# A change to a kernel

A Trainium2 kernel in raw Bass. Each change is traced through the code before it is run; then its result is given, and at the end why.

## The inputs

From the reference program:

~~~python
D_MODEL = 2048
BATCH = 1
SEQ = 128
DEPTH = 1
DEC_BATCH = 1
DEC_SEQ = 256
PAST_LEN = 128
GRID_W = 64
D_MIX = D_MODEL
GLA_WIDTH = D_MIX // 2
GLA_HEADS = 4
GLA_DV = GLA_WIDTH // GLA_HEADS
GLA_DK = GLA_DV // 2
GLA_KDIM = GLA_HEADS * GLA_DK
GLA_RANK = 16
GLA_TAU = 16.0
GLA_CHUNK = 64
HY_WIDTH = D_MIX - GLA_WIDTH
HY_ORDER = 2
HY_SHORT = 3
HY_BANDS = 16
HY_PE_DIM = 1 + 2 * HY_BANDS
HY_FILTER_HIDDEN = 64
HY_TARGET = 1e-2
HY_FAST_PCT = 0.3
HY_SLOW_PCT = 1.5
N_GROUPS = 4
EXP_PER_GROUP = 4
N_EXPERTS = N_GROUPS * EXP_PER_GROUP
TOP_K_IN_GROUP = 2
D_EXPERT = D_MODEL // 4
N_IN_COLS = 2 * GLA_KDIM + 2 * GLA_WIDTH + 2 * GLA_RANK + (HY_ORDER + 1) * HY_WIDTH
EPS = 1e-6
kernel_name = 'hybrid_gla_hyena_hmoe_diffusion_step'
~~~

The reference program's inputs, by name, type and shape:

~~~text
x_prompt: float32 [1, 128, 2048]
x_sample: float32 [1, 256, 2048]
c: float32 [1, 2048]
state_gla_fwd: float32 [1, 1, 4, 128, 256]
state_gla_bwd: float32 [1, 1, 4, 128, 256]
c_ctx: float32 [2048]
w_ada: float32 [1, 2048, 12288]
b_ada: float32 [1, 12288]
g_pre_mix: float32 [1, 2048]
g_post_mix: float32 [1, 2048]
g_pre_ffn: float32 [1, 2048]
g_post_ffn: float32 [1, 2048]
w_in: float32 [1, 2048, 6176]
w_dec_f: float32 [1, 16, 512]
b_dec_f: float32 [1, 512]
w_dec_b: float32 [1, 16, 512]
b_dec_b: float32 [1, 512]
g_gla: float32 [1, 256]
hy_conv_w: float32 [1, 3, 3072]
hy_conv_b: float32 [1, 3072]
hy_w1: float32 [1, 33, 64]
hy_b1: float32 [1, 64]
hy_w2: float32 [1, 64, 64]
hy_b2: float32 [1, 64]
hy_w3: float32 [1, 64, 4096]
hy_freq: float32 [1, 64]
hy_bias: float32 [1, 2, 1024]
g_hy: float32 [1, 1024]
w_out: float32 [1, 2048, 2048]
w_router_grp: float32 [1, 2048, 4]
b_router_grp: float32 [1, 4]
w_router_exp: float32 [1, 2048, 16]
b_router_exp: float32 [1, 16]
w_exp_gate: float32 [1, 16, 2048, 512]
w_exp_up: float32 [1, 16, 2048, 512]
w_exp_down: float32 [1, 16, 512, 2048]
~~~

## The kernel

This version passes the check below. Parts that the changes do not touch are left out, as marked.

~~~python
import math
from contextlib import ExitStack
import numpy as np
import concourse.bass as bass
from concourse import mybir
F32 = mybir.dt.float32
I32 = mybir.dt.int32
ALU = mybir.AluOpType
ACT = mybir.ActivationFunctionType
AX = mybir.AxisListType
P = 128
D = 2048
KT = D // P
SEQ, DEC = 128, 256
NT = (SEQ + DEC) // P
TOK = NT * P
COND = [0, 1, 1]
HEADS, DK, DV, CHUNK = 4, 128, 256, 64
NCH = TOK // CHUNK
# ... lines 20 to 23 left out
BANDS, HID = 16, 64
PE_DIM = 1 + 2 * BANDS
NG, EPG = 4, 4
NE = NG * EPG
DE = 512
EPS = 1e-6
NCOL = 512
COL_Q, COL_K, COL_V, COL_G = 0, 512, 1024, 2048
COL_LR, COL_HY = 3072, 3104
SLOT = 4096
# ... lines 34 to 41 stand in the diff
PI_SAFE = 3.1415925
TILES = [[0], [1, 2]]
NROW = 6
COS, SIN, COS_ODD, SIN_ODD, BACK = 0, 1, 2, 3, 4
NTAB = 10
def shape_constants():
    ident = np.eye(P, dtype=np.float32)
    tri = np.triu(np.ones((P, P), np.float32), 1)
    sel = np.zeros((P, 2, P), np.float32)
    for j in range(4):
        for c in range(2):
            sel[32 * j + c, c] = 1
    total = np.zeros((P, 32), np.float32)
    for j in range(4):
        total[32 * j + np.arange(NG + NE), np.arange(NG + NE)] = 1
    rows = np.concatenate([np.arange(BLK) - BLK, BLK * np.arange(MAXB + 2), BLK * np.arange(TOK // BLK) + 0.5,
                           np.full(MAXB + 1, TOK / P)])
    rows[BLK + MAXB + 2] = -0.5
    tokens = np.arange(P)[:, None] + P * np.arange(NT)[None, :] - TOK
    base = np.concatenate([ident, tri, sel.reshape(P, 2 * P), total, np.tile(rows, (P, 1)), tokens], 1).astype(np.float32)
# ... lines 62 to 83 left out
N_ROWS = BLK + MAXB + 2 + TOK // BLK + MAXB + 1
class Engine:
    def __init__(self, eng, step_sem):
        self.e, self.step, self.n, self.last = eng, step_sem, {}, None
    def op(self, ins, sem=None):
        sem = self.step if sem is None else sem
        ins.then_inc(sem, 1)
        self.n[sem.name] = self.n.get(sem.name, 0) + 1
        self.last = (sem, self.n[sem.name])
    def sync(self):
        self.e.wait_ge(*self.last)
ARENA = 26112
MIX = 6144
AT_ARENA = RING * SLOT
AT_HT = AT_ARENA + ARENA
AT_MOD = AT_HT + KT * TOK
AT_GAIN = AT_MOD + 6 * NCOL
MEM = AT_GAIN + 4 * NCOL
MOE_SLOTS = [0, SLOT, 2 * SLOT, 20480, 30720, 12288, 16384, 34816, 38912]
LOADS_A_EXPERT = 6
def build(nc, T):
    ctx = ExitStack()
    with ctx:
        def sb(name, shape, dt=F32):
            return ctx.enter_context(nc.sbuf_tensor("s_" + name, shape, dt))
        sems = {}
        def S(name):
            if name not in sems:
                sems[name] = ctx.enter_context(nc.semaphore(name))
            return sems[name]
        mem = sb("mem", [P, MEM])
# ... lines 115 to 117 left out
        mod = mem[:, AT_MOD:AT_GAIN].rearrange("p (q n) -> p q n", q=6)
        gain = mem[:, AT_GAIN:MEM].rearrange("p (q n) -> p q n", q=4)
        base = sb("base", [P, 4 * P + 32 + N_ROWS + NT])
        masks = sb("masks", [P, 2, P], I32)
        ones = sb("ones", [P, P])
        reset = sb("reset", [P, TOK])
        attm = sb("attm", [P, 2, 2, P])
        sT = sb("sT", [P, KT, 32])
        modT = sb("modT", [P, 2, 2, KT])
        colA = sb("colA", [P, 50])
        colB = sb("colB", [P, 96])
        hdn = sb("hdn", [P, TOK])
# ... lines 130 to 142 stand in the diff
        at_row = 4 * P + 32
        pos_row = base[:, at_row:at_row + BLK]
        blk_row = base[:, at_row + BLK:at_row + BLK + MAXB + 2]
        over_row = base[:, at_row + BLK + MAXB + 2:at_row + BLK + MAXB + 2 + TOK // BLK]
        none_row = base[:, at_row + N_ROWS - MAXB - 1:at_row + N_ROWS]
        tok_less = base[:, at_row + N_ROWS:at_row + N_ROWS + NT]
        ps = ctx.enter_context(nc.psum_tensor("ps", [P, 8, NCOL], F32))
        def region(start, *shape, rows=P):
            n = int(np.prod(shape))
            assert start + n <= ARENA, (start, n)
            v = arena[0:rows, start:start + n]
# ... lines 154 to 157 left out
            return v.rearrange(f"p ({' '.join(names)}) -> p {' '.join(names)}", **sizes)
        x_sb = region(2 * MIX, NT, D)
        y_sb = region(3 * MIX, NT, D)
        h_tm = region(0, NT, D)
        w1s = region(24576, HID, rows=PE_DIM)
# ... lines 163 to 193 left out
        def at(start, *shape, rows=P):
            v = mem[0:rows, start:start + int(np.prod(shape))]
            names = "abc"[:len(shape)]
            return v.rearrange(f"p ({' '.join(names)}) -> p {' '.join(names)}", **dict(zip(names, shape)))
        wr = at(AT_GAIN, KT, 32)
        br = mem[:, AT_GAIN + 512:AT_GAIN + 512 + NG + NE]
        rt_at = [AT_GAIN + 544]
        rT = region(23040, TOK)
        def small(*shape):
            v = at(rt_at[0], *shape)
            rt_at[0] += int(np.prod(shape))
            assert rt_at[0] <= MEM
            return v
        r_log, r_ex, r_grp = small(NT, NG + NE), small(2, NT, 4), small(NT, 4)
        r_t4, r_pri, r_oh = small(NT, 4), small(NT, 4), small(2, NT, 4)
        r_top, r_t1, r_pg, r_m2 = small(NT), small(NT), small(NT), small(NT)
        r_one, r_pair, r_slot = small(2, NT, NE), small(NT, NE), small(NT, NE)
        r_nb, r_end, r_first, r_cmp = small(NE), small(NE), small(NE), small(NE, TOK // BLK)
        r_sl, r_n, r_pos = small(2 * NT), small(2 * NT), small(2 * NT)
        r_step, r_blk, r_tok = small(2 * NT, MAXB + 2), small(2 * NT, MAXB + 1), small(2 * NT, BLK)
# ... lines 214 to 219 stand in the diff
            return mem[:, MOE_SLOTS[i]:MOE_SLOTS[i] + SLOT].rearrange("p (k n) -> p k n", k=8 if j < 4 else 2)
        hgT = at(43008, KT, BLK)
        heT = at(43008 + KT * BLK, 4, BLK)
        hg = at(AT_MOD, D, rows=BLK)
        he = at(AT_MOD + D, DE, rows=BLK)
        sg = at(AT_GAIN + 512, DE, rows=BLK)
# ... lines 226 to 233 stand in the diff
        uses, used = {}, {b: [] for b in range(8)}
        def nth_read(reader, key):
            names = used[uses[key][0]]
            return sum(reader in uses[k][1] for k in names[:uses[key][2]])
        def wait_read(eng, reader, key):
            eng.wait_ge(S(f"free_{reader}{uses[key][0]}"), nth_read(reader, key))
        def take(pe, bank, key, readers=("dve",)):
            assert key not in uses, key
            if used[bank]:
                for r in uses[used[bank][-1]][1]:
                    wait_read(pe, r, used[bank][-1])
            uses[key] = (bank, readers, len(used[bank]) + 1)
            used[bank].append(key)
        def filled(key):
            return S(f"full{uses[key][0]}")
        def read(eng, key):
            bank, _, nth = uses[key]
            eng.wait_ge(S(f"full{bank}"), nth)
            return bank
        def freed(reader, key):
            return S(f"free_{reader}{uses[key][0]}")
# ... lines 255 to 264 left out
        def slot_done(ins, key=None):
# ... lines 266 to 269 left out
            else:
                ins.then_inc(filled(key), 1)
# ... lines 272 to 278 left out
        ADA_BANK = 6
        ADA_KEYS = ["ada0", "ada1", "ada2", "ada3", "ada4", "ada5"]
        CHUNKS, PIECES = 16, 4
# ... lines 282 to 289 left out
        def piece_src(n):
            q, a, b = chunk_place(n // PIECES)
            rows = n % PIECES * 4 * P
# ... lines 293 to 309 left out
        def _(pe):
            mm, tr = nc.tensor.matmul, nc.tensor.transpose
            pe.wait_ge(S("in_base"), 16)
            pe.wait_ge(S("in_rowsA"), 16 * 6)
            take(pe, 5, "colA")
            tr(ps[:, 5, 0:50], rowsA, ident[0:50, 0:50]).then_inc(filled("colA"), 1)
            pe.wait_ge(S("in_rowsB"), 32)
            take(pe, 4, "colB")
            tr(ps[:, 4, 0:96], rowsB, ident[0:96, 0:96]).then_inc(filled("colB"), 1)
            pe.wait_ge(S("in_mlp"), 16 * 9)
            take(pe, 3, "hid1")
            mm(ps[0:HID, 3, 0:TOK], w1s, pe_sb, start=True, stop=True).then_inc(filled("hid1"), 1)
            def ada_sum(m):
                q, a, b = chunk_place(m)
                key, bank = chunk_key(m), 7
                take(pe, bank, key)
                pe.wait_ge(S("chunk_ready"), m + 1)
                for c in range(2):
                    for j in range(2):
                        r = 32 * (2 * a + j)
                        mi = mm(ps[r:r + 32, bank, b * 256:(b + 1) * 256], one_col[:, c, :],
                                chunk_sums(m)[:, c, j * 256:(j + 1) * 256], start=(c == 0), stop=(c == 1),
                                skip_group_check=True)
                mi.then_inc(filled(key), 1)
            ada_at = [0]
            def ada_step():
# ... lines 336 to 338 left out
                for n in range(8):
                    bank, j = ADA_BANK + n // 4, n % 4
# ... lines 341 to 345 left out
                    if k == KT - 1 and n == 3:
                        m.then_inc(filled(key), 1)
                slot_done(m, key if k == KT - 1 else None)
            def x_turn(kt):
# ... lines 350 to 352 left out
                m.then_inc(filled(f"xT{kt}"), 1)
            pe.wait_ge(S("sT_ready"), 2)
            for k in range(KT):
                ada_step()
                if k == KT - 8:
                    pe.wait_ge(S("hid_ready"), 1)
                    take(pe, 3, "hid2")
                    mm(ps[:, 3, 0:TOK], w2s, ftmp[0:HID, 1, :], start=True, stop=True).then_inc(filled("hid2"), 1)
# ... lines 361 to 364 left out
            def mod_columns(q, bank):
# ... lines 366 to 368 left out
                m.then_inc(filled(f"modT{q}"), 1)
# ... lines 370 to 373 left out
            def project_half(key, kind, w, col0, kh, readers=("act",), between=None, banks=(0, 1, 2, 3),
# ... lines 375 to 377 left out
                for m_ in range(n):
# ... lines 379 to 383 left out
                    for k in range(8):
# ... lines 385 to 393 left out
                        if k == 7 and (m_ < n - 1 or kh == 0):
                            if kh == 1:
                                m.then_inc(filled(bk), 1)
# ... lines 397 to 411 left out
            for k in range(KT):
                j = k % 4
                m = mm(ps[32 * j:32 * j + 32, 4, 0:TOK], wlr[:, k, :], hT[:, k, :], start=(k < 4), stop=(k >= KT - 4),
                       skip_group_check=True)
            m.then_inc(filled("lr"), 1)
            wait_read(pe, "act", "lr")
            pe.wait_ge(S("in_dec"), 128)
            for d in range(2):
                for h in range(HEADS):
                    take(pe, 4 + h % 2, f"la{d}{h}", ("act", "dve"))
                    mm(ps[:, 4 + h % 2, 0:TOK], wdec[:, d, h * DK:(h + 1) * DK], lrT,
                       start=True, stop=True).then_inc(filled(f"la{d}{h}"), 1)
# ... lines 424 to 426 left out
            for d in range(2):
                pe.wait_ge(S("ks_ready"), d + 1)
                for t in range(NT):
# ... lines 430 to 432 left out
                    m.then_inc(filled(f"ks{d}{t}"), 1)
            project("g0", "tm", w_in, COL_G)
            def gla_updates(h):
                wait_read(pe, "act", "ks12")
                wait_read(pe, "act", "v1_2")
                for i in range(5):
                    for d in range(2):
# ... lines 440 to 444 left out
                        m.then_inc(filled(f"upd{h}{i}{d}"), 1)
                    if i < 4:
                        yield
            def gla_scores(h, t):
# ... lines 449 to 452 left out
                m.then_inc(filled(f"att{h}{t}"), 1)
            def gla_output(h, t):
# ... lines 455 to 464 left out
                for d, c in inter:
                    r = CHUNK * (c % 2)
                    m = mm(ps[r:r + CHUNK, o, 0:DV], Pb[d][:, h, c * CHUNK:(c + 1) * CHUNK],
                           Sst[:, d, STATE_IN[d][c], :], start=False, stop=(d, c) == inter[-1],
                           skip_group_check=True)
                m.then_inc(filled(f"o{h}{t}"), 1)
# ... lines 471 to 479 left out
            def hy_turn(hb, part, banks=(2, 3, 2)):
                for t in range(NT):
                    if t == 0:
                        wait_read(pe, "dve", f"hy{hb}{part}_3")
                    key, bank = f"zx{hb}{part}{t}", banks[t]
# ... lines 485 to 488 left out
                    m.then_inc(filled(key), 1)
                    yield
            def transform(src, table, key, bank, readers):
                take(pe, bank, key, readers)
                mm(ps[:, bank, :], dft[:, table, :], src, start=True, stop=True).then_inc(filled(key), 1)
            def filter_taps(ho):
# ... lines 495 to 497 left out
                for t in range(NT):
                    for d in range(2):
                        half, key = slice(HID * d, HID * (d + 1)), f"f{ho}{t}{d}"
                        take(pe, (7, 4, 5, 6, 7, 4)[2 * t + d], key)
                        mm(ps[:, uses[key][0], :], hdn[half, t * P:(t + 1) * P], w3[half, :], start=True,
                           stop=True).then_inc(filled(key), 1)
            def filter_norms(ho):
                pe.wait_ge(S("absf_ready"), NT * (ho + 1))
                for s, tiles in enumerate(TILES):
# ... lines 507 to 509 left out
                    m.then_inc(filled(f"norm{ho}{s}"), 1)
# ... lines 511 to 526 left out
            def conv_back(ho):
                for t in range(NT):
# ... lines 529 to 533 left out
                    m.then_inc(filled(f"c{ho}{t}"), 1)
# ... lines 535 to 561 left out
            def turn_y(g, banks):
                pe.wait_ge(*((S("ygla_ready"), NT * HEADS), (S("yhy_ready"), NT))[g])
                for kt in range(8):
                    bank = banks[kt % 2]
# ... lines 566 to 571 left out
                    m.then_inc(filled(f"yT{g}{kt}"), 1)
# ... lines 573 to 591 left out
            def turn_h2(t):
                pe.wait_ge(S("x2_scaled"), t + 1)
                for g in range(4):
                    key, bank = f"h2T{t}{g}", (0, 1, 2, 4)[g]
# ... lines 596 to 599 left out
                    m.then_inc(filled(key), 1)
            def route(t):
# ... lines 602 to 611 left out
                if t == NT - 1:
                    m.then_inc(filled("routerT"), 1)
# ... lines 614 to 619 left out
            def turn_back(t):
                for g in range(4):
                    key, bank = f"h2{t}{g}", (0, 1, 2, 4)[g]
# ... lines 623 to 625 left out
                    m.then_inc(filled(key), 1)
# ... lines 627 to 629 left out
            for t in range(NT):
                m = mm(ps[:, 6, t * 32:t * 32 + 32], rT[:, t * P:(t + 1) * P], total, start=True, stop=True,
                       skip_group_check=True)
            m.then_inc(filled("router"), 1)
# ... lines 634 to 644 left out
            m.then_inc(filled("rank"), 1)
            def turn_rows():
                for i in range(2):
                    for q in range(8):
                        k = 8 * i + q
                        m = tr(ps[:, 2 + i, q * BLK:(q + 1) * BLK], hg[:, k:D:KT], ident[0:BLK, 0:BLK])
                    m.then_inc(S("x_turns"), 1)
            def choose_rows(i):
                last = used[2 + i][-1]
                for r in uses[last][1]:
                    wait_read(pe, r, last)
                for q in range(8):
                    k = 8 * i + q
                    for t in range(NT):
                        m = mm(ps[:, 2 + i, q * BLK:(q + 1) * BLK], h_tm[:, t, k:D:KT], r_here[:, t, :], start=(t == 0),
                               stop=(t == NT - 1), skip_group_check=True)
# ... lines 661 to 664 left out
            choose_rows(0)
            pe.wait_ge(S("slots_ready"), 1)
            take(pe, 7, "index")
            mm(ps[0:BLK, 7, 0:MAXB + 1], ones[:, 0:BLK], none_row, start=True, stop=False)
            for i in range(2 * NT):
# ... lines 670 to 675 stand in the diff
                pe.sem_inc(S(f"used{j}"), 1)
            def weights_in(e, j):
                i = LOADS_A_EXPERT * e + j
                pe.wait_ge(S(f"w{i % len(MOE_SLOTS)}"), 16 * (i // len(MOE_SLOTS) + 1))
            def expert_block(e, b):
                pe.wait_ge(S("he_ready"), b + 1)
                pe.wait_ge(S("x_turned"), b * 2 + 2)
                for kh in range(2):
                    for which in range(2):
                        weights_in(e, 2 * kh + which)
                    for k in range(8):
                        for which in range(2):
                            half = slice(BLK * which, BLK * (which + 1))
                            m = mm(ps[half, 0, :], hgT[:, kh * 8 + k, :], weights(e, 2 * kh + which)[:, k, :],
                                   start=(kh + k == 0), stop=(kh * 8 + k == KT - 1), skip_group_check=True)
# ... lines 691 to 693 left out
                pe.nop(nofuse=True)
                turn_rows()
                pe.wait_ge(S("he_ready"), b + 2)
                pe.nop(nofuse=True)
                for q in range(4):
                    m = tr(ps[:, 1, q * BLK:(q + 1) * BLK], he[:, q:DE:4], ident[0:BLK, 0:BLK])
# ... lines 700 to 703 left out
                for kh in range(2):
                    weights_in(e, 4 + kh)
                    for k in range(2):
                        for n in range(4):
                            half = slice(BLK * (n % 2), BLK * (n % 2 + 1))
                            m = mm(ps[half, 4 + n // 2, :], heT[:, 2 * kh + k, :],
                                   weights(e, 4 + kh)[:, k, n * NCOL:(n + 1) * NCOL],
                                   start=(kh + k == 0), stop=(kh + k == 2), skip_group_check=True)
                    m.then_inc(S(f"used{4 + kh}"), 1)
            first = 0
            for e in range(NE):
                end = pe.value_load(tab_i[0:1, e:e + 1], min_val=1, max_val=MAXB)
# ... lines 716 to 730 stand in the diff
            sp.dma_start(rowsA[16:32, :], T["c"][0].rearrange("(k p) -> k p", p=P)).then_inc(S("in_rowsA"), 16)
            sp.dma_start(rowsA[32:40, :], T["g_hy"][0].rearrange("(k p) -> k p", p=P)).then_inc(S("in_rowsA"), 16)
            sp.dma_start(rowsA[40:42, :], T["g_gla"][0].rearrange("(k p) -> k p", p=P)).then_inc(S("in_rowsA"), 16)
            sp.dma_start(rowsA[42:46, :], T["b_dec_f"][0].rearrange("(k p) -> k p", p=P)).then_inc(S("in_rowsA"), 16)
            sp.dma_start(rowsA[46:50, :], T["b_dec_b"][0].rearrange("(k p) -> k p", p=P)).then_inc(S("in_rowsA"), 16)
            sp.dma_start(base[:, :], T["k_base"]).then_inc(S("in_base"), 16)
            pieces = [0]
            def load_piece():
                n = pieces[0]
                pieces[0] += 1
                if n < 2:
                    sp.wait_ge(*released[max(i for i in range(KT) if loads[i][0] == 2)])
                else:
                    sp.wait_ge(S("piece_used"), n - 1)
                v = piece_view(n).rearrange("p k (j c) -> p k j c", j=2)
                for j in range(2):
                    sp.dma_start(v[:, :, j, :], piece_src(n)[:, :, j, :]).then_inc(S(f"piece{n % 2}"), 16)
            for i, (slot, src) in enumerate(loads):
                before = [n for n in range(i) if loads[n][0] == slot]
                if before:
                    sp.wait_ge(*released[before[-1]])
# ... lines 752 to 754 left out
                sp.dma_start(v, src).then_inc(S(f"ring{slot}"), 16)
# ... lines 756 to 758 left out
            def load_weights(e, j):
# ... lines 760 to 764 left out
                sp.dma_start(weights(e, j), w).then_inc(S(f"w{i}"), 16)
            for s in range(RING):
                if s < 2:
                    sp.wait_ge(*released[max(i for i in range(len(loads)) if loads[i][0] == s)])
                else:
                    sp.wait_ge(S("piece_used"), CHUNKS * PIECES)
                load_weights(0, s)
            wait_read(sp, "dve", "c32")
            load_weights(0, 3)
            sp.wait_ge(S("x2_ready"), NT)
            load_weights(0, 4)
            for t in range(NT):
                wait_read(sp, "act", f"h2{t}3")
                sp.dma_start(h_dram[t * P:(t + 1) * P, :], h_tm[:, t, :]).then_inc(S("h_stored"), 16)
            sp.wait_ge(filled("router"), uses["router"][2])
            load_weights(1, 1)
            load_weights(1, 2)
            sp.wait_ge(S("h_stored"), 16 * NT)
            sp.wait_ge(S("x_turns"), 3)
            load_weights(0, 5)
            load_weights(1, 0)
            sp.wait_ge(S("tables_ready"), 1)
            for e in range(NE):
                done = sp.value_load(tab_i[0:1, e:e + 1], min_val=1, max_val=MAXB)
                for j in range(LOADS_A_EXPERT):
                    later = LOADS_A_EXPERT * e + j + len(MOE_SLOTS)
                    if later < LOADS_A_EXPERT * NE:
# ... lines 792 to 801 stand in the diff
            g.op(nc.gpsimd.memset(sT[:, :, :], 0.0), S("sT_zero"))
            g.op(nc.gpsimd.memset(mod[:, :, :], 0.0), S("rows_zero"))
            g.op(nc.gpsimd.memset(gain[:, :, :], 0.0), S("rows_zero"))
            g.op(nc.gpsimd.memset(wdec, 0.0), S("wdec_zero"))
            g.op(nc.gpsimd.memset(ones[:, :], 1.0))
# ... lines 807 to 810 left out
            g.op(nc.gpsimd.memset(attm[:, :, :, :], 0.0))
# ... lines 812 to 815 left out
            bias = T["b_ada"][0].rearrange("(q j n) -> j q n", j=4, n=NCOL)
            for c in range(2):
                pool.dma_start(mod[c:P:32, :, :], bias).then_inc(S("in_rows"), 16)
            for i, name in enumerate(("g_pre_mix", "g_post_mix", "g_pre_ffn", "g_post_ffn")):
# ... lines 820 to 837 left out
            for h in range(HEADS):
                if h == 0:
                    pool.wait_ge(S("ks_ready"), 2)
                else:
                    wait_read(pool, "dve", f"o{h - 1}2")
                for d, name in enumerate(("state_gla_fwd", "state_gla_bwd")):
                    pool.dma_start(Sst[:, d, 2, :], T[name][0, 0, h]).then_inc(S("in_s0"), 16)
                wait_read(pool, "dve", f"upd{h}11")
# ... lines 846 to 853 stand in the diff
            pool.dma_start(dft, T["k_dft"].rearrange("p (i m) -> p i m", m=P)).then_inc(S("in_dft"), 16)
            for hb in range(2):
                for o in range(2):
                    ho = 2 * hb + o
                    cols = slice(hb * HALF, (hb + 1) * HALF)
# ... lines 859 to 866 left out
            for c in range(2):
                pool.dma_start(gate_dram[c].rearrange("(j n) -> j n", j=4), mod[c:P:32, 2, :]
                               ).then_inc(S("gate_rows"), 16)
            wait_read(pool, "dve", "c32")
            for t in range(NT):
                pool.dma_start(x_sb[:, t, :], x_rows[t]).then_inc(S("in_x_again"), 16)
            pool.wait_ge(S("gate_rows"), 32)
            wait_read(pool, "act", "yT17")
            for t in range(NT):
                pool.dma_start(y_sb[:, t, :], gate_dram[COND[t]:COND[t] + 1, :].broadcast_to([P, D])
# ... lines 877 to 881 left out
            pool.dma_start(wr[:, :, 0:NG], wrg.rearrange("(k p) n -> p k n", p=P)).then_inc(S("in_router"), 16)
            pool.dma_start(wr[:, :, NG:NG + NE], wre.rearrange("(k p) n -> p k n", p=P)).then_inc(S("in_router"), 16)
            pool.dma_start(br[:, 0:NG], T["b_router_grp"].broadcast_to([P, NG])).then_inc(S("in_router"), 16)
            pool.dma_start(br[:, NG:NG + NE], T["b_router_exp"].broadcast_to([P, NE])).then_inc(S("in_router"), 16)
            pool.wait_ge(S("h_stored"), 16 * NT)
# ... lines 887 to 893 stand in the diff
                nc.gpsimd.tensor_copy(idx_now[:, :], idx_i[:, bass.ds(b, 1)]).then_inc(S("idx_in"), 1)
                pool.wait_ge(S("idx_in"), b)
                pool.nop(nofuse=True)
                pool.indirect_dma_start(out=hg, out_offset=None, in_=h_dram,
                                        in_offset=bass.IndirectOffsetOnAxis(ap=idx_now[:, :], axis=0),
                                        bounds_check=TOK - 1, oob_is_err=False).then_inc(S("x_gathered"), 16)
            def gather_y(index, tiles):
                for t in tiles:
                    for r in range(2):
# ... lines 903 to 909 stand in the diff
            pool.wait_ge(S("in_gate"), 16 * NT)
            stored = pool.value_load(tab_i[0:1, NE:NE + 1], min_val=NE - 1, max_val=MAXB - 1)
# ... lines 912 to 929 stand in the diff
            A = nc.scalar.activation
            def load(dst, src, sem):
                act.dma_start(dst, src).then_inc(S(sem), 16)
            load(rowsB[0:72, :], T["hy_conv_w"][0].rearrange("j (m p) -> (j m) p", p=P), "in_rowsB")
            load(rowsB[72:96, :], T["hy_conv_b"][0].rearrange("(m p) -> m p", p=P), "in_rowsB")
# ... lines 935 to 940 left out
            for t in range(NT):
                load(x_sb[:, t, :], x_rows[t], "in_x")
            wait_read(act, "dve", "colA")
            act.wait_ge(S("sT_zero"), 1)
            for c in range(2):
                a.op(A(sT[:, :, c], colA[:, 16 * c:16 * c + 16], ACT.Silu), S("sT_ready"))
            act.wait_ge(S("sin_arg"), 1)
            a.op(A(ftmp[0:HID, 1, :], ftmp[0:HID, 0, :], ACT.Sin), S("hid_ready"))
            def squares(src, junk, col):
                a.sync()
                a.op(A(junk, src, ACT.Square, accum_out=stat[:, col:col + 1]))
# ... lines 952 to 998 left out
            def gate_rows(i, t):
                copy_out(f"g{i}_{t}", gtm[:, t, i * NCOL:(i + 1) * NCOL], ACT.Silu)
# ... lines 1001 to 1087 left out
            for nb in range(4):
                for t in range(NT):
# ... lines 1090 to 1095 left out
                    a.op(A(h_tm[:, t, nb * NCOL:(nb + 1) * NCOL], ps[:, b, :], ACT.Square,
                           accum_out=stat[:, c:c + 1]), freed("act", key))
# ... lines 1098 to 1101 left out
            b = read(act, "routerT")
            a.op(A(rT, ps[:, b, 0:TOK], ACT.Copy), freed("act", "routerT"))
            def h_rows(t):
                for g in range(4):
                    b = read(act, f"h2{t}{g}")
                    a.op(A(h_tm[:, t, g * NCOL:(g + 1) * NCOL], ps[:, b, :], ACT.Copy), freed("act", f"h2{t}{g}"))
            h_rows(0)
            act.wait_ge(S("exp_arg"), 1)
            a.op(A(r_ex.rearrange("p a t e -> p (a t e)"), r_ex.rearrange("p a t e -> p (a t e)"), ACT.Exp), S("exp_done"))
            h_rows(1)
            h_rows(2)
            def turned(value):
                for i in range(2):
                    act.wait_ge(S("x_turns"), value + i)
                    A(hgT[:, 8 * i:8 * i + 8, :].rearrange("p k s -> p (k s)"), ps[:, 2 + i, :],
# ... lines 1117 to 1148 stand in the diff
        def _(dve):
            v = Engine(dve, S("dve_step"))
            ve = nc.vector
            rms_n = [0]
            def inverse_roots(col, n):
                rms_n[0] += 1
                dve.wait_ge(S("rms"), rms_n[0])
                v.op(ve.reciprocal(stat[:, col:col + n], stat[:, col:col + n]))
                v.sync()
            v.op(ve.memset(stat[:, 62:63], EPS), S("eps_ready"))
            b = read(dve, "colA")
            v.op(ve.tensor_copy(colA[:, :], ps[:, b, 0:50]), freed("dve", "colA"))
            b = read(dve, "colB")
            v.op(ve.tensor_copy(colB[:, :], ps[:, b, 0:96]), freed("dve", "colB"))
            def sine_argument(key, bcol, n_rows):
                b = read(dve, key)
                u, n = ftmp[0:n_rows, 0, :], ftmp[0:n_rows, 1, :]
                v.op(ve.tensor_scalar(u, ps[0:n_rows, b, 0:TOK], fcol[0:n_rows, bcol:bcol + 1], fcol[0:n_rows, 2:3],
                                      ALU.add, ALU.mult),
                     freed("dve", key))
# ... lines 1169 to 1202 left out
            def ada_steps():
                for m in range(CHUNKS):
                    before = [i for i in range(m) if SUMS_AT[i] == SUMS_AT[m]]
                    if before:
                        bank, _, nth = uses[chunk_key(before[-1])]
                        dve.wait_ge(S(f"full{bank}"), nth)
                    for i in range(PIECES):
                        n = PIECES * m + i
                        dve.wait_ge(S(f"piece{n % 2}"), 32 * (n // 2 + 1))
                        for k in range(4):
                            for c in range(2):
# ... lines 1214 to 1216 left out
                                else:
                                    if c == 0:
                                        v.sync()
                                    last = (k == 3 and c == 1)
# ... lines 1221 to 1259 left out
            LAST = (CHUNK - 1, 0)
            chunks = lambda x: x.rearrange("p h (c s) -> p (h c) s", s=CHUNK)
            for d in range(2):
# ... lines 1263 to 1269 left out
                last = chunks(Bb[d])[:, :, LAST[d]:LAST[d] + 1].to_broadcast([P, HEADS * NCH, CHUNK])
# ... lines 1271 to 1296 left out
            def state_updates(h):
                for i in range(5):
# ... lines 1299 to 1302 left out
                    for d in range(2):
                        c, old, new = SCAN[d][i]
                        key = f"upd{h}{i}{d}"
                        upd, sem = ps[:, read(dve, key), 0:DV], freed("dve", key)
# ... lines 1307 to 1357 left out
            def filter_sums(ho, meanwhile):
# ... lines 1359 to 1372 left out
                dve.wait_ge(filled(f"norm{ho}1"), uses[f"norm{ho}1"][2])
# ... lines 1374 to 1487 left out
            def weigh_rows(nb, t):
                js = slice(nb * NCOL, (nb + 1) * NCOL)
# ... lines 1490 to 1532 left out
            def step(ins, sem=None):
                v.op(ins, sem)
                v.sync()
# ... lines 1536 to 1582 left out
            step(ve.scalar_tensor_tensor(out=r_slot, in0=r_first.unsqueeze(1).to_broadcast([P, NT, NE]), scalar=float(BLK),
                                         in1=rank, op0=ALU.mult, op1=ALU.add), freed("dve", "rank"))
# ... lines 1585 to 1587 left out
            step(ve.tensor_reduce(r_sl, r_one.rearrange("p r t e -> p (r t) e"), AX.X, ALU.add))
            for i in range(2 * NT):
                v.op(ve.tensor_scalar(r_tok[:, i, :], pos_row, r_sl[:, i:i + 1], float(-BLK), ALU.subtract, ALU.is_equal))
            v.sync()
            v.op(ve.tensor_tensor(r_here, r_tok[:, 0:NT, :], r_tok[:, NT:2 * NT, :], ALU.add), S("first_rows"))
            for i in range(2 * NT):
                v.op(ve.tensor_scalar(r_step[:, i, :], blk_row, r_sl[:, i:i + 1], None, ALU.is_le, ALU.add,
                                      accum_out=r_n[:, i:i + 1]))
            v.sync()
            v.op(ve.tensor_tensor(r_blk, r_step[:, :, 0:MAXB + 1], r_step[:, :, 1:MAXB + 2], ALU.subtract))
            step(ve.scalar_tensor_tensor(out=r_pos, in0=r_n, scalar=-float(BLK), in1=r_sl, op0=ALU.mult, op1=ALU.add))
            for i in range(2 * NT):
                v.op(ve.tensor_scalar(r_tok[:, i, :], pos_row, r_pos[:, i:i + 1], tok_less[:, i % NT:i % NT + 1],
                                      ALU.is_equal, ALU.mult), S("slots_ready") if i == 2 * NT - 1 else None)
# ... lines 1602 to 1654 stand in the diff
        "w_router_grp", "b_router_grp", "w_router_exp", "b_router_exp", "w_exp_gate", "w_exp_up", "w_exp_down"]
_OUTS = [("y_prompt", (1, SEQ, D)), ("y_sample", (1, DEC, D)), ("new_fwd", (1, 1, HEADS, DK, DV)),
         ("new_bwd", (1, 1, HEADS, DK, DV))]
def kernel(**inputs):
    import concourse.bacc as bacc
    from concourse.bass_utils import run_bass_kernel_spmd
# ... lines 1661 to 1663 left out
    T = {name: nc.dram_tensor("in_" + name, a.shape, mybir.dt.from_np(a.dtype), kind="ExternalInput").ap()
         for name, a in arrays.items()}
    for name, shape in _OUTS:
        T[name] = nc.dram_tensor("out_" + name, shape, F32, kind="ExternalOutput").ap()
# ... lines 1668 to 1670 left out
~~~

## The check

Each version is built for the chip and then run in the instruction-level simulator with its race detector on. The run must end, and the outputs must be finite and agree with the reference within bounds. A version can fail by a data race, a semaphore race, a deadlock, NaN or inf, wrong values, a read of memory that it has not written, or a refusal by the build. The simulator fills memory that was never written with NaN and refuses most reads of bytes that still belong to an earlier tile.

## Change 1, to the kernel above

~~~diff
--- before.py
+++ after.py
@@ -34,8 +34,8 @@
 RING = 3
 BLK = 64
 MAXB = NE + (2 * TOK - 2) // BLK
-Y_ROWS = NE * BLK + 3 * DEC
-NO_ROW = 4096
+Y_ROWS = (NE - 1) * BLK + 3 * DEC
+ORDER = (1, 2, 0)
 MAGIC = 1.5 * 2.0 ** 23
 TWO_PI_HI = 6.28125
 TWO_PI_LO = 2 * math.pi - TWO_PI_HI
@@ -130,13 +130,11 @@
         stat = sb("stat", [P, 64])
         decs = sb("decs", [P, 2, HEADS, NCH])
         one_col = sb("one_col", [P, 2, 32])
-        slot_i = sb("slot_i", [P, 2, NT], I32)
         wpair = sb("wpair", [P, 2, NT])
         tab_i = sb("tab_i", [P, NE + 1], I32)
         idx_i = sb("idx_i", [BLK, MAXB + 1], I32)
         idx_now = sb("idx_now", [BLK, 1], I32)
         early_i = sb("early_i", [P, 2 * NT], I32)
-        late_i = sb("late_i", [P, 2 * NT], I32)
         ident, tri = base[:, 0:P], base[:, P:2 * P]
         sel = base[:, 2 * P:4 * P].rearrange("p (c m) -> p c m", c=2)
         total = base[:, 4 * P:4 * P + 32]
@@ -214,6 +212,9 @@
         r_sel = at(rt_at[0], NT, EPG * NG)
         small(NT * EPG * NG)
         r_here = small(NT, BLK)
+        r_share, r_row = small(2 * NT), small(2 * NT)
+        r_last = at(AT_GAIN, 2 * NT, BLK)
+        scat = attm.rearrange("p a b c -> p (a b c)")[:, 0:NT * P].rearrange("p (t n) -> p t n", t=NT)
         junk = region(25600, DV)
         def weights(e, j):
             i = (LOADS_A_EXPERT * e + j) % len(MOE_SLOTS)
@@ -226,8 +227,10 @@
         ysl = at(AT_GAIN + 1024, 2, NCOL)
         yga_at = [MOE_SLOTS[i] + o for i in (6, 7, 8) for o in (0, D)]
         yga = [[at(yga_at[2 * t + r], D) for r in range(2)] for t in range(NT)]
+        gate_sb = [at(MOE_SLOTS[0] + c * D, 4, NCOL) for c in range(2)]
+        ysq = at(MOE_SLOTS[1], 4, NCOL)
         h_dram = nc.dram_tensor("h_rows", [TOK, D], F32).ap()
-        y_dram = nc.dram_tensor("y_slots", [Y_ROWS, D], F32).ap()
+        y_dram = nc.dram_tensor("y_slots", [Y_ROWS + 1, D], F32).ap()
         gate_dram = nc.dram_tensor("gate_rows", [2, D], F32).ap()
         x_rows = [T["x_prompt"][0], T["x_sample"][0, 0:P], T["x_sample"][0, P:2 * P]]
         out_rows = [T["y_prompt"][0], T["y_sample"][0, 0:P], T["y_sample"][0, P:2 * P]]
@@ -670,6 +673,13 @@
                 m = mm(ps[0:BLK, 7, 0:MAXB + 1], r_tok[:, i, :], r_blk[:, i, :], start=False, stop=(i == 2 * NT - 1))
             m.then_inc(filled("index"), 1)
             choose_rows(1)
+            pe.wait_ge(S("last_rows"), 1)
+            take(pe, 6, "scatter", ("act",))
+            for t in range(NT):
+                for c in range(2):
+                    m = mm(ps[BLK * c:BLK * (c + 1), 6, t * P:(t + 1) * P], r_last[:, t, :], ident[:, :],
+                           start=True, stop=True, skip_group_check=True)
+            m.then_inc(filled("scatter"), 1)
             pe.wait_ge(S("tables_ready"), 1)
             nblk = pe.value_load(tab_i[0:1, NE - 1:NE], min_val=NE, max_val=MAXB)
             for j in range(LOADS_A_EXPERT):
@@ -716,15 +726,40 @@
                 with pe.Fori(first, end) as b:
                     expert_block(e, b)
                 first = end
+            def gate_rows(c):
+                for j in range(4):
+                    m = mm(ps[:, j, :], sel[32 * j:32 * j + 2, c, :], mod[32 * j:32 * j + 2, 5, :], start=True, stop=True)
+                m.then_inc(S("gates_up"), 1)
+            def stored_rows(t, bank, js):
+                for j in js:
+                    mm(ps[:, bank + j, :], ident[:, :], yga[t][0][:, j * NCOL:(j + 1) * NCOL], start=True, stop=False)
+            def kept_rows(t, bank):
+                for j in range(4):
+                    half = slice(BLK * (j % 2), BLK * (j % 2 + 1))
+                    m = mm(ps[:, bank + j, :], scat[half, t, :], ysl[half, j // 2, :], start=False, stop=True)
+                m.then_inc(S("rows_up"), 1)
+            wait_read(pe, "act", "scatter")
+            pe.wait_ge(S("x_turned"), nblk * 2 + 2)
+            pe.nop(nofuse=True)
+            gate_rows(1)
+            pe.wait_ge(S("pairs_joined"), 1)
+            stored_rows(ORDER[0], 4, (2, 3))
             pe.wait_ge(S("y_read_act"), nblk + 1)
             pe.wait_ge(S("y_read_dve"), nblk + 1)
             pe.nop(nofuse=True)
-            for c in range(2):
-                for j in range(4):
-                    key = f"gate1{j}{c}"
-                    take(pe, 4 * c + j, key)
-                    mm(ps[:, 4 * c + j, :], sel[32 * j:32 * j + 2, c, :], mod[32 * j:32 * j + 2, 5, :],
-                       start=True, stop=True).then_inc(filled(key), 1)
+            stored_rows(ORDER[0], 4, (0, 1))
+            pe.wait_ge(S("gates_kept"), 1)
+            gate_rows(0)
+            kept_rows(ORDER[0], 4)
+            pe.wait_ge(S("gates_kept"), 2)
+            pe.wait_ge(S("pairs_joined"), 2)
+            stored_rows(ORDER[1], 0, range(4))
+            kept_rows(ORDER[1], 0)
+            pe.wait_ge(S("pairs_joined"), 3)
+            pe.wait_ge(S("rows_gated"), 1)
+            pe.wait_ge(S("rows_squared"), 1)
+            stored_rows(ORDER[2], 4, range(4))
+            kept_rows(ORDER[2], 4)
         @block.sync
         def _(sp):
             sp.dma_start(rowsA[0:16, :], T["c_ctx"].rearrange("(k p) -> k p", p=P)).then_inc(S("in_rowsA"), 16)
@@ -792,10 +827,14 @@
                         sp.wait_ge(S(f"used{j}"), done + 1)
                         sp.nop(nofuse=True)
                         load_weights(*divmod(later, LOADS_A_EXPERT))
-            for t in range(NT):
-                sp.wait_ge(S("out_ready"), t + 1)
+            for n, t in enumerate(ORDER[:2]):
+                sp.wait_ge(S("out_ready"), n + 1)
                 sp.dma_start(out_rows[t], yga[t][0]).then_inc(S("out_done"), 16)
-            sp.wait_ge(S("out_done"), 16 * NT)
+            for half in range(2):
+                c = slice(half * (D // 2), (half + 1) * (D // 2))
+                sp.wait_ge(S("out_ready"), half + 3)
+                sp.dma_start(out_rows[ORDER[2]][:, c], yga[ORDER[2]][0][:, c]).then_inc(S("out_done"), 16)
+            sp.wait_ge(S("out_done"), 16 * (NT + 1))
         @block.gpsimd
         def _(pool):
             g = Engine(pool, S("pool_step"))
@@ -846,8 +885,11 @@
                 for d, name in enumerate(("new_fwd", "new_bwd")):
                     pool.dma_start(T[name][0, 0, h], Sst[:, d, 1, :]).then_inc(S("state_out"), 16)
             for i in range(3):
-                rows = slice((NE * BLK) + i * DEC, (NE * BLK) + (i + 1) * DEC)
+                rows = slice((NE - 1) * BLK + i * DEC, (NE - 1) * BLK + (i + 1) * DEC)
                 pool.dma_start(y_dram[rows, :], T["x_sample"][0]).then_inc(S("y_filled"), 16)
+            pool.wait_ge(S("in_base"), 16)
+            pool.dma_start(y_dram[Y_ROWS:Y_ROWS + 1, :].rearrange("o (r n) -> (o r) n", r=8), base[2:10, 2 * P:4 * P]
+                           ).then_inc(S("y_filled"), 16)
             wait_read(pool, "dve", "o32")
             wait_read(pool, "act", "o32")
             pool.dma_start(decay, T["k_decay"][:, :, 0:HALF]).then_inc(S("in_decay"), 16)
@@ -887,7 +929,6 @@
             pool.wait_ge(S("tables_ready"), 1)
             wait_read(pool, "dve", "index")
             nblk = pool.value_load(tab_i[0:1, NE - 1:NE], min_val=NE, max_val=MAXB)
-            last = pool.value_load(tab_i[0:1, NE - 2:NE - 1], min_val=1, max_val=MAXB - 1)
             def fetch(b):
                 pool.wait_ge(S("x_turns"), b * 2 + 1)
                 pool.nop(nofuse=True)
@@ -903,7 +944,7 @@
                         i = r * NT + t
                         pool.indirect_dma_start(out=yga[t][r], out_offset=None, in_=y_dram,
                                                 in_offset=bass.IndirectOffsetOnAxis(ap=index[:, i:i + 1], axis=0),
-                                                bounds_check=Y_ROWS - 1, oob_is_err=False
+                                                bounds_check=Y_ROWS, oob_is_err=False
                                                 ).then_inc(S(f"y_gathered{t}{r}"), 16)
             with pool.Fori(1, nblk) as b:
                 fetch(b)
@@ -912,18 +953,12 @@
             pool.wait_ge(S("x_gathered"), stored * 16)
             pool.nop(nofuse=True)
             pool.dma_start(gate_dram[1:2, 0:1], gate_dram[0:1, 0:1]).then_inc(S("x_gathered"), 16)
-            pool.wait_ge(S("y_stored"), last * 32 + 1)
+            pool.wait_ge(S("y_stored"), stored * 32 + 1)
             pool.nop(nofuse=True)
             pool.wait_ge(S("slots_split"), 1)
-            i = LOADS_A_EXPERT * NE - 1
+            i = LOADS_A_EXPERT * NE - 2
             pool.wait_ge(S(f"w{i % len(MOE_SLOTS)}"), 16 * (i // len(MOE_SLOTS) + 1))
-            gather_y(early_i, range(1))
-            for r in range(2):
-                pool.wait_ge(S(f"y_gathered0{r}"), 16)
-            pool.wait_ge(S("y_stored"), nblk * 32 + 1)
-            pool.nop(nofuse=True)
-            gather_y(late_i, range(1))
-            gather_y(slot_i.rearrange("p r t -> p (r t)"), range(1, NT))
+            gather_y(early_i, ORDER)
         @block.scalar
         def _(act):
             a = Engine(act, S("act_step"))
@@ -1117,32 +1152,49 @@
                       ACT.Copy).then_inc(S("x_turned"), 1)
             act.wait_ge(S("tables_ready"), 1)
             nblk = act.value_load(tab_i[0:1, NE - 1:NE], min_val=NE, max_val=MAXB)
-            act.wait_ge(S("y_filled"), 16 * 3)
+            act.wait_ge(S("y_filled"), 16 * 4)
+            stored = act.value_load(tab_i[0:1, NE:NE + 1], min_val=NE - 1, max_val=MAXB - 1)
             act.sem_inc(S("y_read_act"), 1)
             act.sem_inc(S("y_stored"), 1)
             turned(2)
-            with act.Fori(0, nblk) as b:
+            b = read(act, "scatter")
+            a.op(A(scat, ps[:, b, 0:NT * P].rearrange("p (t n) -> p t n", t=NT), ACT.Copy), freed("act", "scatter"))
+            def silu(b):
                 act.wait_ge(S("used3"), b + 2)
                 act.wait_ge(S("he_ready"), b + 1)
                 A(sg, ps[BLK:2 * BLK, 0, :], ACT.Silu).then_inc(S("sg_ready"), 1)
-                turned(b * 2 + 4)
+            def keep_rows(b):
                 act.wait_ge(S("used5"), b + 2)
                 act.wait_ge(S("y_stored"), b * 32 + 1)
                 A(ysl[:, 0, :], ps[:, 4, :], ACT.Copy).then_inc(S("y_read_act"), 1)
+            with act.Fori(0, stored) as b:
+                silu(b)
+                turned(b * 2 + 4)
+                keep_rows(b)
                 act.wait_ge(S("y_read_act"), b + 2)
                 act.wait_ge(S("y_read_dve"), b + 2)
                 rows = y_dram[bass.ds(b * BLK, BLK), :].rearrange("r (a c n) -> r a c n", a=2, c=2)
                 for c in range(2):
                     act.dma_start(rows[:, :, c, :], ysl[c * BLK:(c + 1) * BLK, :, :]).then_inc(S("y_stored"), 16)
             def weigh(t):
-                act.wait_ge(S(f"y_gathered{t}0"), 32 if t == 0 else 16)
+                act.wait_ge(S(f"y_gathered{t}0"), 16)
                 a.op(A(yga[t][0], yga[t][0], ACT.Copy, scale=wpair[:, 0, t:t + 1]), S("y_weighed"))
-            weigh(0)
-            for t in range(NT):
-                if t + 1 < NT:
-                    weigh(t + 1)
-                act.wait_ge(S("y_added"), t + 1)
-                squares(yga[t][0], y_sb[:, 0, :], 32 + t)
+            def keep_gates(n, c):
+                act.wait_ge(S("gates_up"), n)
+                a.op(A(gate_sb[c], ps[:, 0:4, :], ACT.Copy), S("gates_kept"))
+            silu(stored)
+            turned(stored * 2 + 4)
+            weigh(ORDER[0])
+            weigh(ORDER[1])
+            keep_rows(stored)
+            keep_gates(1, 1)
+            weigh(ORDER[2])
+            keep_gates(2, 0)
+            for n, t in enumerate(ORDER):
+                act.wait_ge(S("rows_up"), n + 1)
+                bank = 4 if n % 2 == 0 else 0
+                a.op(A(ysq, ps[:, bank:bank + 4, :], ACT.Square, accum_out=stat[:, 32 + t:33 + t]), S("rows_squared"))
+                a.sync()
                 roots(32 + t, 1, D)
             act.wait_ge(S("state_out"), 16 * 2 * HEADS)
         @block.vector
@@ -1602,53 +1654,68 @@
             v.op(ve.tensor_scalar(tab_i[:, NE:NE + 1], r_end[:, NE - 1:NE], -1.0, None, ALU.add))
             v.sync()
             v.op(ve.tensor_copy(tab_i[:, 0:NE], r_end), S("tables_ready"))
-            v.op(ve.tensor_copy(slot_i.rearrange("p r t -> p (r t)"), r_sl))
+            v.op(ve.tensor_scalar(r_first[:, 0:1], r_end[:, NE - 1:NE], float(BLK), float(-BLK), ALU.mult, ALU.add))
+            v.sync()
+            step(ve.tensor_scalar(r_n, r_sl, r_first[:, 0:1], 1.0, ALU.is_ge, ALU.mult))
+            step(ve.tensor_tensor(r_share, r_n, wpair.rearrange("p r t -> p (r t)"), ALU.mult))
+            for i in range(2 * NT):
+                v.op(ve.tensor_scalar(r_last[:, i, :], pos_row, r_pos[:, i:i + 1], r_share[:, i:i + 1],
+                                      ALU.is_equal, ALU.mult))
+            v.sync()
+            v.op(ve.tensor_tensor(r_last[:, 0:NT, :], r_last[:, 0:NT, :], r_last[:, NT:2 * NT, :], ALU.add), S("last_rows"))
             b = read(dve, "index")
             v.op(ve.tensor_copy(idx_i[:, :], ps[0:BLK, b, 0:MAXB + 1]), freed("dve", "index"))
-            v.op(ve.tensor_scalar(r_first[:, 0:1], r_end[:, NE - 2:NE - 1], float(BLK), None, ALU.mult))
-            v.sync()
-            step(ve.tensor_scalar(r_n, r_sl, r_first[:, 0:1], float(NO_ROW), ALU.is_ge, ALU.mult))
-            step(ve.tensor_tensor(r_pos, r_sl, r_n, ALU.add))
-            v.op(ve.tensor_copy(early_i[:, :], r_pos))
-            step(ve.tensor_tensor(r_n, r_sl, r_n, ALU.subtract))
-            step(ve.tensor_scalar(r_n, r_n, float(NO_ROW), None, ALU.add))
-            step(ve.tensor_copy(late_i[:, :], r_n), S("slots_split"))
+            step(ve.tensor_scalar(r_row, r_sl, -1.0, float(Y_ROWS), ALU.mult, ALU.add))
+            step(ve.tensor_tensor(r_row, r_row, r_n, ALU.mult))
+            step(ve.tensor_tensor(r_row, r_row, r_sl, ALU.add))
+            step(ve.tensor_copy(early_i[:, :], r_row), S("slots_split"))
             dve.wait_ge(S("tables_ready"), 1)
             nblk = dve.value_load(tab_i[0:1, NE - 1:NE], min_val=NE, max_val=MAXB)
             for name in ("he_ready", "he_turned", "y_read_dve"):
                 dve.sem_inc(S(name), 1)
-            with dve.Fori(0, nblk) as b:
+            def hidden(b):
                 dve.wait_ge(S("used3"), b + 2)
                 dve.wait_ge(S("sg_ready"), b + 1)
                 ve.tensor_tensor(he, sg, ps[0:BLK, 0, :], ALU.mult).then_inc(S("he_ready"), 1)
                 dve.wait_ge(S("he_turns"), b + 1)
                 ve.tensor_copy(heT.rearrange("p k s -> p (k s)"), ps[:, 1, 0:4 * BLK]).then_inc(S("he_turned"), 1)
+            def keep_rows(b):
                 dve.wait_ge(S("used5"), b + 2)
                 dve.wait_ge(S("y_stored"), b * 32 + 1)
                 ve.tensor_copy(ysl[:, 1, :], ps[:, 5, :]).then_inc(S("y_read_dve"), 1)
-            dve.wait_ge(S("y_stored"), nblk * 32 + 1)
-            dve.nop(nofuse=True)
-            def combine(t):
-                dve.wait_ge(S("y_weighed"), t + 1)
+            stored = dve.value_load(tab_i[0:1, NE:NE + 1], min_val=NE - 1, max_val=MAXB - 1)
+            with dve.Fori(0, stored) as b:
+                hidden(b)
+                keep_rows(b)
+            def join(n):
+                t = ORDER[n]
+                dve.wait_ge(S("y_weighed"), n + 1)
+                dve.wait_ge(S(f"y_gathered{t}1"), 16)
                 y0, y1 = yga[t]
-                dve.wait_ge(S(f"y_gathered{t}1"), 32 if t == 0 else 16)
                 v.op(ve.scalar_tensor_tensor(out=y0, in0=y1, scalar=wpair[:, 1, t:t + 1], in1=y0, op0=ALU.mult,
-                                             op1=ALU.add), S("y_added"))
-                v.sync()
-                if t < 2:
-                    for j in range(4):
-                        read(dve, f"gate1{j}{t}")
-                v.op(ve.tensor_tensor(y1.rearrange("p (j n) -> p j n", j=4), y0.rearrange("p (j n) -> p j n", j=4),
-                                      ps[:, 4 * COND[t]:4 * COND[t] + 4, :], ALU.mult))
-            def add_residual(t):
+                                             op1=ALU.add), S("pairs_joined"))
+            def gated(n):
+                t = ORDER[n]
+                bank = 4 if n % 2 == 0 else 0
+                dve.wait_ge(S("rows_up"), n + 1)
+                dve.wait_ge(S("gates_kept"), 2 if COND[t] == 0 else 1)
+                v.op(ve.tensor_tensor(yga[t][1].rearrange("p (j n) -> p j n", j=4), ps[:, bank:bank + 4, :],
+                                      gate_sb[COND[t]], ALU.mult), S("rows_gated"))
+            def add_residual(n, parts):
+                t = ORDER[n]
                 inverse_roots(32 + t, 1)
-                v.op(ve.scalar_tensor_tensor(out=yga[t][0], in0=yga[t][1], scalar=stat[:, 32 + t:33 + t],
-                                             in1=x_sb[:, t, :], op0=ALU.mult, op1=ALU.add), S("out_ready"))
-            combine(0)
-            for t in range(1, NT):
-                combine(t)
-                add_residual(t - 1)
-            add_residual(NT - 1)
+                for i in range(parts):
+                    c = slice(i * (D // parts), (i + 1) * (D // parts))
+                    v.op(ve.scalar_tensor_tensor(out=yga[t][0][:, c], in0=yga[t][1][:, c], scalar=stat[:, 32 + t:33 + t],
+                                                 in1=x_sb[:, t, c], op0=ALU.mult, op1=ALU.add), S("out_ready"))
+            hidden(stored)
+            join(0)
+            keep_rows(stored)
+            join(1)
+            join(2)
+            for n in range(NT):
+                gated(n)
+                add_residual(n, 1 if n < 2 else 2)
 _INS = ["x_prompt", "x_sample", "c", "state_gla_fwd", "state_gla_bwd", "c_ctx", "w_ada", "b_ada", "g_pre_mix",
         "g_post_mix", "g_pre_ffn", "g_post_ffn", "w_in", "w_dec_f", "b_dec_f", "w_dec_b", "b_dec_b", "g_gla",
         "hy_conv_w", "hy_conv_b", "hy_w1", "hy_b1", "hy_w2", "hy_b2", "hy_w3", "hy_freq", "hy_bias", "g_hy", "w_out",
~~~

### Trace

1. Diff, hunk by hunk.
- Constants: `Y_ROWS` = 15·64 + 768 = 1728; `ORDER = (1, 2, 0)`; `NO_ROW` gone.
- Buffers: `slot_i` and `late_i` go. `r_share`, `r_row`, `r_last` (at AT_GAIN), `scat` (over `attm`), `gate_sb` (weight slot 0) and `ysq` (slot 1) come. `y_dram` gets one row beyond `Y_ROWS`.
- PE: a "scatter" matmul set in bank 6; a new tail using banks 0-7 with `gates_up`, `rows_up`, `pairs_joined`, `gates_kept`, `rows_gated`, `rows_squared`.
- SP: output order, with the last tile in two halves.
- Pool: fill rows moved, zero row added, a single gather with `early_i`.
- ACT and DVE: the last block is peeled off the loop, with a new combine.
- DVE: tables for the last block's shares.

2. Space. `small` starts at 544. The sizes are 96+48+12+192+144+18+726 = 1236, then 48, 192 and 12: 1488. 544+1488 = 2032 ≤ 2048, so the assert holds. `r_last` takes 384 floats at AT_GAIN, over `wr`. PE read `wr` before "router" filled, and DVE has read that result. `sg` begins at +512, so `r_last` survives until PE reads it.

3. Do `r_share` (2020) and `r_row` (2026) get hit by `ysl` (+1024..+2048) or others by `sg` too early? The first expert block needs `he_ready` ≥ 1. DVE's `sem_inc` of it follows `step(... early_i ...)`, which syncs. ACT writes `sg` and `ysl[:, 0, :]`, and DVE writes `ysl[:, 1, :]`, only after that block's matmuls. Closed.

4. Values. `r_first[:,0:1]` = 64·nblk − 64. `r_n` = 1 when the slot lies in the last block. `r_pos` is (slot mod 64) − 64 and is no longer overwritten; it matches `pos_row` = p − 64. `r_share` = r_n·wpair, in the same (r t) order. `r_row` = (1728 − sl)·r_n + sl. For nblk = 16, slot 970 goes to 1728 and slot 959 stays. For nblk = 27, stored rows end at 1664 < 1728. All gather indices are ≤ 1728 = `bounds_check`, so every `yga` row is written.

5. Is row 1728 written? It comes from `base[2:10, 2 * P:4 * P]`, which is `sel` rows 2 to 9. Ones stand only in rows 32j+c, so these are 8·256 = 2048 zeros. `in_base` is waited for. ACT waits `y_filled` ≥ 64 before its +1 on `y_stored`, and the gather waits for `stored * 32 + 1`, the full sum. Ordered.

6. Slot overlap of the gather. `yga` uses slots 6, 7 and 8, whose last loads are 87, 88 and 89 (expert 14). Each expert has at least one block, so expert 14 ends by block nblk−1 (exclusive). `y_stored` ≥ stored·32+1 implies blocks 0..nblk−2 are done. Expert 15 uses loads 90 to 95, slots 0 to 5. The wait on i = 94 is slot 4, value 16·11, its final count. Closed. `x_sb` is 24576..30720, away from all of these.

7. `gate_sb` and `ysq` overwrite loads 90 and 91. ACT writes them after `gates_up` and `rows_up`, which PE raises after all blocks. `mod` row 5 begins at AT_MOD+2560, just past `he` (ends +2560). Intact.

8. Scatter. `r_last[:, t, :]` is K=128, M=64; with `ident` the output is 64 slots × 128 tokens, once in each half. DVE raises `last_rows` without needing PE after `tables_ready`, so no cycle forms. ACT copies to `scat` after PE's work on `attm`. Whether a left-out line uses `attm` later cannot be seen.

9. `kept_rows`: chunk n of an expert's output is in bank 4+n//2, half n%2. `ysl[half, j // 2, :]` with half j%2 is that chunk. Operands share start partition 0 or 64. Unused slots have zero share, and `hg` overlays memset/loaded `mod` data, so products stay finite. Each bank opens with `start=True` on all 128 partitions and closes with the half-height matmul. Other groups open in other banks. Correct sum.

10. Loop counts. `x_turned`: 2 at the start, plus 2 for each of nblk blocks: 2·nblk+2, equal to PE's wait. ACT's `turned(stored*2+4)` waits for 2·stored+5 at most; PE's turns reach 3+2·nblk, the same. `y_read_act`: 1 + stored + 1 = nblk+1. Middle trip b = 7: ACT waits `used3` 9, `used5` 9 and `y_stored` 225 = 1+7·32. Good.

11. Deadlock in the tail? Pool's gather depends only on blocks before the last. ACT: silu, turned, weigh(1), weigh(2), keep_rows, keep_gates(1,1), weigh(0), keep_gates(2,0). DVE: hidden, join(0), keep_rows, join(1), join(2). PE: last block, gate_rows(1), pairs_joined 1, y_read waits, gates_kept 1, gate_rows(0), kept, gates_kept 2, pairs_joined 2. Every wait names an earlier item in another list. No cycle.

12. PSUM overwrites. Banks 2 and 3 are freed by `x_turned`; bank 0 by `he_ready`; bank 1's wait is in left-out lines 700-703. Banks 6 and 7 are freed by the scatter read and by DVE's "index" copy, which precedes `pairs_joined`. The third tile reuses banks 4-7 after `rows_gated` 1 and `rows_squared` 1. Banks 0-3 for tile 2 follow `gates_kept` 2. Closed.

13. Read against read: after `rows_up`, ACT's `Square` and DVE's `gated` both read the same four banks, and nothing orders them. The Trainium skill, "PSUM — Partial Sum Buffer", says two engines reading one bank and quadrant also collide on the chip. Whether the simulator's detector counts two reads is not shown. `take` already admits keys with readers `("act", "dve")`, but the order of those reads is left out. This stays open as the main risk.

14. Write-after-read on `yga[t][0]`: `add_residual` follows `rows_up` n+1, so PE has finished reading. `ysq` rewrites follow `a.sync()`. The gate index for tile 0 waits `gates_kept` 2. Roots are consumed in `ORDER` on both engines. Outputs: `out_ready` 1, 2, 3, 4 and `out_done` 64.

15. Weighing: arithmetic, counts, slots and ordering of writes close. The riskiest access is the paired ACT/DVE read of banks 4-7 after `rows_up`; no writer is involved, and the next write is closed by `pe.wait_ge(S("rows_squared"), 1)` with its `rows_gated` twin. The forecast is a pass, with a bank conflict as the alternative.

Verdict before the run: it passes the check (chance of passing: 74 in 100).

### Result

The version failed with a data race.

~~~text
PsumBankConflict: PSUM bank conflict (core 0): DVE READ(ps) and the earlier Activation READ(ps) both use PSUM bank 4, partitions 0-31, and nothing orders them: the earlier instruction is Activation instruction #372 and engine DVE is only synchronized with Activation instructions through #370.
Prior Instruction I-5844 : ACT Activation wait:S[rows_up]>=1 out=[dt.float32@s_mem_set+4096:[[49664, 128], [1, 2048]], dt.float32@s_stat_set+33:[[64, 128], [1, 1]]] in=[dt.float32@ps_set+2048:[[4096, 128], [1, 2048]], 0, 1, 0] func=ActivationFunctionType.Square  update:S[rows_squared]++1
Current Instruction I-7979 : DVE TensorTensor wait:S[gates_kept]>=1 out=[dt.float32@s_mem_set+36864:[[49664, 128], [1, 2048]]] in=[dt.float32@ps_set+2048:[[4096, 128], [1, 2048]], dt.float32@s_mem_set+2048:[[49664, 128], [1, 2048]]] op=AluOpType.mult  update:S[rows_gated]++1
~~~

## Trying a fix

Step 13 found this: the ACT `Square` and DVE `gated` multiply, both released by `rows_up`, read `ps_set+2048`, bank 4 onward, unordered. `Square` must finish first; a DVE wait for `rows_squared` at `n + 1` supplies that for all three tiles.

~~~diff
--- before.py
+++ after.py
@@ -1699,4 +1699,5 @@
                 bank = 4 if n % 2 == 0 else 0
                 dve.wait_ge(S("rows_up"), n + 1)
+                dve.wait_ge(S("rows_squared"), n + 1)
                 dve.wait_ge(S("gates_kept"), 2 if COND[t] == 0 else 1)
                 v.op(ve.tensor_tensor(yga[t][1].rearrange("p (j n) -> p j n", j=4), ps[:, bank:bank + 4, :],
~~~

Each multiply now follows the `Square` of its own tile. No cycle forms: `Square` n needs only `rows_up`, and the third `rows_up` needs `rows_gated` 1, which follows `rows_squared` 1. All joins precede `gated(0)`. Only ACT raises `rows_squared`, in order, so later increments do no harm. The remaining risk is a fault the first one hid, such as a left-out use of `attm` or an untested tail value. Chance of passing: 85 in 100.

The patched version passed the check.

The pass confirms that the added wait orders both reads for all three tiles; the patched version was not run on a chip. It cures the fault and gives up the overlap of each `Square` with its tile's multiply. The `rows_up` wait kept in `gated` is now redundant. "`Square` must finish first" is too strong: ACT waiting for `rows_gated` at n + 1 would order them too. No other printed place needs it.

## Why change 1 failed

The Trainium skill's "PSUM — Partial Sum Buffer" decides it: two engines may not be in one bank and quadrant at once, reads against reads included. Before the change, `squares` read `yga[t][0]` in SBUF, and only DVE read the gate banks.

On a chip (not run) an overlap of the two reads would be harmful: the skill page reports status 1004 and mostly wrong data for colliding readers, a ScalarE read with a VectorE read among the measured pairs.

The trace in hindsight. Step 13 found the pair and cited the rule, then left it open because the simulator's view of two reads was "not shown". The page it cited counts read against read as a collision, so the pair had to be ordered. Step 15 then discounted it with "no writer is involved". That is true of the pair, but by the same page it does not make the pair safe. The appeal to `take` with `("act", "dve")` proved nothing, as two readers of a key may be ordered by other waits. What decides it is printed: both `rows_up` waits use n + 1, and both raises of `gates_kept` come before the first `Square` in ACT's order.

Steps 4, 6 and 10 hold on a recount. Step 11's finding of no cycle also survives the added wait, since no `Square` waits for the multiply of its own tile.

To carry over. When a change puts two of TensorE, ScalarE and VectorE on one PSUM bank and quadrant, check that some wait orders their accesses there, even if both only read. Two readers that each wait on the producer's semaphore are not ordered against each other by those waits.
